# A change to a kernel

A Trainium2 kernel in raw Bass. Each change is traced through the code before it is run; then its result is given, and at the end why.

## The inputs

From the reference program:

~~~python
D_MODEL = 1024
BATCH = 1
SEQ = 512
DEPTH = 1
HEAD_DIM = 64
ATTN_GROUPS = ((128, 1), (512, 4), (2048, 16))
HEADS_PER_GROUP = 4
N_ATTN_HEADS = HEADS_PER_GROUP * len(ATTN_GROUPS)
ATTN_WIDTH = N_ATTN_HEADS * HEAD_DIM
ATTN_OUT_WIDTH = HEADS_PER_GROUP * HEAD_DIM
CONV_WIDTH = D_MODEL
CONV_K = 3
N_BUCKETS = 32
MAX_DISTANCE = 2048
N_EXPERTS = 32
TOP_K = 4
D_EXPERT = D_MODEL
SWIGLU_LIMIT = 7.0
SWIGLU_ALPHA = 1.702
MOE_BLOCK = 128
EPS = 1e-6
IN_SPLITS = (CONV_WIDTH, CONV_WIDTH, CONV_WIDTH, ATTN_WIDTH, ATTN_WIDTH, ATTN_WIDTH, D_MODEL, D_MODEL)
IN_WIDTH = sum(IN_SPLITS)
IN_CUTS = tuple(int(c) for c in np.cumsum(IN_SPLITS)[:-1])
kernel_name = "hybrid_gated_conv_dilated_attn_moe"
_drawn_inputs = setup_inputs
def setup_inputs(seed: int = 0) -> dict:
    key = jax.random.key(seed)
    ks = jax.random.split(key, 20)
    f32 = jnp.float32
    nrm = lambda k, shape, scale: jax.random.normal(k, shape, f32) * scale
    return {
        "x": nrm(ks[0], (BATCH, SEQ, D_MODEL), 1.0),
        "norm1_g": 1.0 + nrm(ks[1], (DEPTH, D_MODEL), 0.01),
        "w_in": nrm(ks[2], (DEPTH, D_MODEL, IN_WIDTH), D_MODEL ** -0.5),
        "q_norm_g": 1.0 + nrm(ks[3], (DEPTH, HEAD_DIM), 0.01),
        "k_norm_g": 1.0 + nrm(ks[4], (DEPTH, HEAD_DIM), 0.01),
        "rel_bias": nrm(ks[5], (N_BUCKETS, N_ATTN_HEADS), 0.1),
        "conv_w": nrm(ks[6], (DEPTH, CONV_K, CONV_WIDTH), CONV_K ** -0.5),
        "w_branch_conv": nrm(ks[7], (DEPTH, CONV_WIDTH, D_MODEL), CONV_WIDTH ** -0.5),
        "w_branch_attn": nrm(ks[8], (DEPTH, ATTN_OUT_WIDTH, D_MODEL), ATTN_OUT_WIDTH ** -0.5),
        "w_out": nrm(ks[9], (DEPTH, D_MODEL, D_MODEL), D_MODEL ** -0.5),
        "norm2_g": 1.0 + nrm(ks[10], (DEPTH, D_MODEL), 0.01),
        "w_router": nrm(ks[11], (DEPTH, D_MODEL, N_EXPERTS), D_MODEL ** -0.5),
        "b_router": nrm(ks[12], (DEPTH, N_EXPERTS), 0.01),
        "w_gate_up": nrm(ks[13], (DEPTH, N_EXPERTS, D_MODEL, 2 * D_EXPERT), D_MODEL ** -0.5),
        "b_gate_up": nrm(ks[14], (DEPTH, N_EXPERTS, 2 * D_EXPERT), 0.01),
        "w_down": nrm(ks[15], (DEPTH, N_EXPERTS, D_EXPERT, D_MODEL), D_EXPERT ** -0.5),
        "b_down": nrm(ks[16], (DEPTH, N_EXPERTS, D_MODEL), 0.01),
    }
def setup_inputs(seed=0):
    import zlib
    import numpy as np
    out = dict(_drawn_inputs(seed))
    spreads = {}
    factors = {'q_norm_g': 6.342, 'k_norm_g': 8.0, 'rel_bias': 2.986, 'b_gate_up': 8.0, 'b_down': 8.0}
    for name, (base, spread) in spreads.items():
        noise = np.random.default_rng([zlib.crc32(name.encode()), seed]).standard_normal(out[name].shape)
        drawn = base * np.exp(spread * noise) if base else spread * noise
        out[name] = __import__('jax').numpy.asarray(drawn.astype(out[name].dtype))
    for name, factor in factors.items():
        out[name] = (out[name] * factor).astype(out[name].dtype)
    return out
~~~

## The kernel

This version passes the check below. Parts that the changes do not touch are left out, as marked.

~~~python
import math
from contextlib import ExitStack
import numpy as np
import concourse.bass as bass
from concourse import mybir
F32 = mybir.dt.float32
F32R = mybir.dt.float32r
BF16 = mybir.dt.bfloat16
U32 = mybir.dt.uint32
ALU = mybir.AluOpType
ACT = mybir.ActivationFunctionType
AX = mybir.AxisListType
P = 128
D = 1024
S = 512
NB = S // P
KD = D // P
# ... lines 18 to 23 left out
NE = 32
TOPK = 4
# ... lines 26 to 35 left out
MAXBLK = NE + MAXOVER
NCOL = MAXBLK + 1
OUT_OF_RANGE = 1 << 14
# ... lines 39 to 44 left out
C_ID, C_TRI, C_BLK, C_ONE, C_IOTA = 0, 128, 256, 384, 512
C_TOK, C_RMOD, C_SPARE, C_REC = 640, 644, 645, 646
NREC = NB * TOPK
# ... lines 48 to 94 left out
CPE = 12
# ... lines 96 to 160 left out
def hybrid_block(nc, x, norm1_g, w_in, q_norm_g, k_norm_g, rel_bias, conv_w, w_branch_conv,
                 w_branch_attn, w_out, norm2_g, w_router, b_router, w_gate_up, b_gate_up, w_down,
                 b_down, consts, buckets, out):
    ctx = ExitStack()
    with ctx:
        def sb(name, shape, dt=F32):
            return ctx.enter_context(nc.sbuf_tensor(name, shape, dt))
        def sem(name):
            return ctx.enter_context(nc.semaphore(name))
        vec_dram = nc.dram_tensor("toeplitz_vectors", (NH, (NSH + 2) * VEC), F32, kind="Internal").ap()
        h2_dram = nc.dram_tensor("expert_inputs", (S, D), F32, kind="Internal").ap()
        slot_dram = nc.dram_tensor("slot_records", (P * NCOL, 2), U32, kind="Internal").ap()
        ps = ctx.enter_context(nc.psum_tensor("ps", [P, 8, 512], F32))
# ... lines 174 to 180 stand in the diff
        ublk = sb("ublk", [P, NCOL + 2], U32)
        fill = sb("fill", [P, FILL])
        raw = sb("raw", [P, RAW, CH])
        w_hi = sb("w_hi", [P, UN, UH], F32R)
        w_lo = sb("w_lo", [P, UN, UH], F32R)
        zT = sb("zT", [P, 2, KD, S], F32R)
        oT = sb("oT", [P, 2, 2, S], F32R)
        r1 = sb("r1", [P, 4 * D])
        r2 = sb("r2", [P, 6 * D])
        r3 = sb("r3", [P, 9 * 512])
        work = sb("work", [P, 4 * D])
        with nc.sbuf_tensor("hT", [P, 2, KD, S], F32R) as hT:
            pass
        more_raw = sb("more_raw", [P, XRAW - RAW, CH])
        xT = sb("xT", [P, 2 * KD, P], F32R)
        ident = cst[:, C_ID:C_ID + P]
        ones = cst[:, C_ONE:C_ONE + P]
        xin = r1[:, :].rearrange("p (b d) -> p b d", b=NB)
        v_sb = r1[:, 0:NB * AW].rearrange("p (b d) -> p b d", b=NB)
        t1 = r1[:, :].rearrange("p (k s) -> p k s", k=KD)
# ... lines 201 to 208 stand in the diff
        bk_sb = r2[0:BUCKETS + 1, 0:(NSH + 2) * VEC]
        vec_sb = r2[0:NH, (NSH + 2) * VEC:2 * (NSH + 2) * VEC]
        g2b = r2[:, 4 * D:5 * D]
        tail = r2[:, 4 * D:6 * D]
        oh = tail[:, 0:512].rearrange("p (a e) -> p a e", e=NE)
        ohk = tail[:, 0:512].rearrange("p (b k e) -> p b k e", b=NB, k=TOPK)
        msk = tail[:, 512:640].rearrange("p (b e) -> p b e", b=NB)
        k4 = tail[:, 640:768].rearrange("p (b e) -> p b e", b=NB)
        gmat = tail[:, 768:896].rearrange("p (b e) -> p b e", b=NB)
        sg1 = tail[:, 896:1024].rearrange("p (b e) -> p b e", b=NB)
        lgt = tail[:, 1024:1152].rearrange("p (b e) -> p b e", b=NB)
        r16 = tail[:, 1152:1152 + NREC]
# ... lines 221 to 224 left out
        idx8 = tail[:, 1792:1824].bitcast(U32).rearrange("p (b k) -> p b k", b=NB)
# ... lines 226 to 234 left out
        bpart = r3[0:3 * NE, 0:D].bitcast(BF16)
        braw = r3[0:3 * NE, D:3 * D]
        btmp = r3[0:3 * NE, 3 * D:4 * D].bitcast(BF16)
        lgT = r3[0:NE, D + MAXBLK * P // 2:D + MAXBLK * P // 2 + S]
        sel = r3[0:3 * NE, D:D + MAXBLK * P // 2].bitcast(BF16).rearrange("p (g n) -> p g n", n=P)
        cu = work[:, 0:1024].rearrange("p (m s) -> p m s", m=2)
        yv = work[:, 1024:2048].rearrange("p (m s) -> p m s", m=2)
        prob = work[:, 2048:2816]
        pT = work[:, 2816:3584]
        relm = work[0:BUCKETS + 1, 3584:3584 + NH]
        stage = work[0:34 + KD, 3600:3728]
# ... lines 246 to 252 stand in the diff
        ov2 = work[:, 3584:3584 + MAXOVER * NE].rearrange("p (j e) -> p j e", e=NE)
        xTh, xTl = xT[:, 0:KD], xT[:, KD:2 * KD]
        aT = oT[:, :, :, :].rearrange("p a b (c n) -> p (a b c) n", n=P)
        aTh, aTl = aT[:, 0:KD], aT[:, KD:2 * KD]
        bk_A, bk_B, bk_D, bk_T = 0, 2, 4, 6
        x_in = [sem(f"x_in{b}") for b in range(NB)]
# ... lines 259 to 299 left out
        down_bias_in, gates_ok, gT_pe, gT_ok, down_bias_pe, x2_biased = [
            sem(n) for n in ("down_bias_in", "gates_ok", "gT_pe", "gT_ok", "down_bias_pe", "x2_biased")]
# ... lines 302 to 305 left out
        column_ok = sem("column_ok")
        hot_ok = sem("hot_ok")
        turned_pe = sem("turned_pe")
# ... lines 309 to 320 left out
        BEGIN, ACT0, ACT1, ROWS0, ROWS1 = range(5)
        FIRST_ROWS = 3
        def tile(g, which):
            return 4 * g + (1 + which)
        def hi_tile(g, which):
            return 4 * g + which
        def unit_base(g):
            return UF if isinstance(g, int) and g == 0 else UPE * g + (UF - 8)
# ... lines 329 to 335 left out
        def front_source(c):
            name, i = CHUNKS[c]
            cols = slice(256 * i, 256 * i + 256)
# ... lines 339 to 376 left out
        def _(sp):
            sp.dma_start(bk_sb, buckets).then_inc(bk_in, 16)
            sp.dma_start(relm[0:BUCKETS, :], rel_bias).then_inc(bk_in, 16)
            sp.dma_start(cst[:, :], consts).then_inc(c_in, 16)
# ... lines 381 to 404 left out
            for c in range(RAW, NF):
# ... lines 406 to 410 left out
                if CHUNKS[c] == ("wo", 3):
                    sp.wait_ge(merged_ok, KD)
                    for b in range(NB):
                        sp.dma_start(x2[:, b, :], x_v[:, b, :]).then_inc(x2_in, 16)
                    sp.dma_start(g2b, bass.AP(
                        norm2_g.tensor, norm2_g.offset, [[0, P], [1, D]])).then_inc(g2_in, 16)
                    sp.dma_start(wr_sb, w_router[0].rearrange("(k p) e -> p k e", p=P)).then_inc(wr_in, 16)
                    sp.dma_start(br_sb, bass.AP(b_router.tensor, b_router.offset, [[0, P], [1, NE]])).then_inc(wr_in, 16)
            def load_expert(g, c, e, first=False, what=None):
                dst, slot, _ = expert_raw(g, c)
                if not first:
                    sp.wait_ge(split_lo, unit_base(g) + (2 * c - 2 * XRAW + 2))
                c = c if what is None else what
                if c < 8:
                    half, k0 = c // 4, 2 * (c % 4)
                    src = w_gate_up[0][bass.ds(e, 1)].rearrange("o (p k) (s n) -> p (o k s) n", p=P, s=2)[
                        :, 2 * k0:2 * k0 + 4, 512 * half:512 * half + 512]
                    dst = dst.rearrange("p (a n) -> p a n", a=4)
                else:
                    half, k0 = (c - 8) // 2, 2 * (c % 2)
                    src = w_down[0][bass.ds(e, 1)].rearrange("o (h p k) n -> p (o h) k n", h=2, p=P)[
# ... lines 432 to 439 left out
                load_expert(0, c, 0, first=True)
            sp.wait_ge(h2_ok, NB)
            for b in range(NB):
                sp.dma_start(h2_v[:, b, :], h2[:, b, :]).then_inc(h2_out, 16)
            for c in range(XRAW, 8):
# ... lines 445 to 451 stand in the diff
            sp.wait_ge(over_ok, 1)
            sp.wait_ge(blocks_ok, 2)
            nblk = sp.value_load(ublk[0:1, NCOL:NCOL + 1], min_val=NE, max_val=MAXBLK)
            with sp.If(nblk > NE):
                with sp.Fori(NE, nblk) as g:
                    e = sp.value_load(ublk[0:1, bass.ds(g, 1)], min_val=0, max_val=NE - 1)
                    before = sp.value_load(ublk[0:1, bass.ds(g - 1, 1)], min_val=0, max_val=NE - 1)
                    for c in range(CPE):
                        load_expert(g, c, e if c < 8 else before)
            last_e = sp.value_load(ublk[0:1, bass.ds(nblk - 1, 1)], min_val=0, max_val=NE - 1)
            for c in range(4):
                load_expert(nblk, c, last_e, what=8 + c)
        @block.tensor
        def _(pe):
# ... lines 466 to 483 left out
            pe.transpose(ps[:, 7, 0:34 + KD], stage, ident[0:34 + KD, 0:34 + KD]).then_inc(pe_small, 1)
# ... lines 485 to 488 left out
            for k in range(KD):
                for b in range(NB):
                    last = pe.transpose(ps[:, k, P * b:P * b + P], xin[:, b, P * k:P * k + P], ident)
# ... lines 492 to 581 left out
            for kind, n in STEPS:
# ... lines 583 to 588 left out
                elif kind == "S":
# ... lines 590 to 595 left out
            for k in range(KD):
                for b in range(NB):
                    last = pe.transpose(ps[:, k, P * b:P * b + P], x2[:, b, P * k:P * k + P], ident)
# ... lines 599 to 609 left out
            for b in range(NB):
                last = pe.transpose(ps[:, 1, NE * b:NE * b + NE], lgT[:, P * b:P * b + P], ident[0:NE, 0:NE])
            last.then_inc(logit_rows_pe, 1)
            pe.wait_ge(chosen_ok, 1)
            pe.matmul(ps[:, 1, 0:P], cst[:, C_TRI:C_TRI + P], msk.rearrange("p b e -> p (b e)"),
                      start=True, stop=False)
            for c in range(NB - 1):
                later = NB - 1 - c
                last = pe.matmul(ps[:, 1, NE * (c + 1):P].rearrange("p (b e) -> p b e", b=later), ones,
                                 msk[:, c:c + 1, :].to_broadcast([P, later, NE]), start=False, stop=(c == NB - 2))
            last.then_inc(ranks_pe, 1)
# ... lines 621 to 630 stand in the diff
            pe.matmul(ps[:, 3, 0:NE], nb_all, cst[0:NE, C_TRI:C_TRI + NE], start=True, stop=True)
            pe.matmul(ps[:, 3, NE:2 * NE], nb_all, cst[0:NE, C_TRI:C_TRI + NE], start=True, stop=False)
            pe.matmul(ps[:, 3, NE:2 * NE], nb_all, ident[0:NE, 0:NE], start=False, stop=True).then_inc(offsets_pe, 1)
            def turn_rows(half):
                for k in range(4):
                    last = pe.transpose(ps[:, bk_T + half, P * k:P * k + P],
                                        xs[:, 4 * half + k::KD], ident)
                last.then_inc(turned_pe, 1)
            def turn_act(half):
                for k in range(4):
                    last = pe.transpose(ps[:, bk_T + half, P * k:P * k + P], act[:, half, k::4], ident)
                last.then_inc(turned_pe, 1)
# ... lines 643 to 647 left out
            nblk = pe.value_load(ublk[0:1, NCOL:NCOL + 1], min_val=NE, max_val=MAXBLK)
            def gate_up(g, j):
# ... lines 650 to 652 left out
                pe.wait_ge(split_lo, unit_base(g) + (j + 1))
                if k == 0:
                    for s in range(2):
                        pe.matmul(ps[:, base + s, :], sel[:, bass.ds(g, 1), :],
                                  bpart[:, D * s + 512 * half:D * s + 512 * half + 512],
                                  start=True, stop=False)
                for s in range(2):
                    c = slice(512 * s, 512 * s + 512)
# ... lines 661 to 663 left out
            def down(g, pos, k):
                wh, wl = expert_unit(0, pos), expert_unit(1, pos)
                pe.wait_ge(split_lo, unit_base(g) + (pos + 1))
                for s in range(2):
                    c = slice(512 * s, 512 * s + 512)
                    last = three(ps[:, bk_D + s, :], aTh[:, k, :], aTl[:, k, :], wh[:, c], wl[:, c],
                                 k == 0, k == KD - 1)
                last.then_inc(used, 1)
            def next_rows(g, half):
                if half == 0:
                    pe.wait_ge(xs_in, 16 * g + 32)
# ... lines 675 to 704 stand in the diff
                pe.wait_ge(turned_read, tile(g, BEGIN))
                for j in range(16):
                    if j == 8:
                        pe.wait_ge(act_ok, 2 * g + 1)
                    gate_up(g, j)
                    if j == 1:
# ... lines 711 to 716 left out
                pe.wait_ge(turned_read, tile(g, ACT1))
# ... lines 718 to 723 left out
            pe.wait_ge(turned_read, tile(nblk, BEGIN))
            pe.wait_ge(act_ok, 2 * nblk)
            turn_act(0)
            pe.wait_ge(act_ok, 2 * nblk + 1)
            turn_act(1)
            pe.wait_ge(y_ok, 2 * nblk)
            pe.wait_ge(turned_read, tile(nblk, ACT1))
            for k in range(KD):
                down(nblk, k, k)
        @block.scalar
        def _(sc):
# ... lines 735 to 741 left out
            for b in range(NB):
# ... lines 743 to 745 left out
                nc.scalar.activation(work[:, 0:D] if b % 2 == 0 else work[:, D:2 * D], xin[:, b, :], ACT.Square,
                                     accum_out=stat[:, b:b + 1]).then_inc(ssq, 1)
            sc.wait_ge(ssq, NB)
            nc.scalar.activation(stat[:, 4:8], stat[:, 0:4], ACT.Sqrt, scale=1.0 / D,
# ... lines 750 to 848 left out
            def split_expert(g, c):
                chunk, slot, nth = expert_raw(g, c)
                sc.wait_ge(xraw_in[slot], 16 * nth)
                sc.wait_ge(used, unit_base(g) + (2 * c - XUN + 2))
                nc.scalar.activation(expert_pair(0, c), chunk, ACT.Copy).then_inc(split_hi, 2)
            sc.wait_ge(sum_ok, 1)
            nc.scalar.activation(stat[:, 16:20], stat[:, 12:16], ACT.Sqrt, scale=1.0 / D,
# ... lines 856 to 860 left out
            for c in range(3):
                split_expert(0, c)
# ... lines 863 to 867 left out
            for c in range(3, XUN // 2):
                split_expert(0, c)
            for half in range(2):
                sc.wait_ge(turned_pe, 2 + half)
                nc.scalar.activation(xTh[:, 4 * half:4 * half + 4, :],
                                     ps[:, bk_T + half, :].rearrange("p (k n) -> p k n", n=P),
                                     ACT.Copy).then_inc(turned_hi, 1)
            sc.wait_ge(blocks_ok, 2)
            nblk = sc.value_load(ublk[0:1, NCOL:NCOL + 1], min_val=NE, max_val=MAXBLK)
            def turned(g, which, dst, bank):
                sc.wait_ge(turned_pe, tile(g, which))
                nc.scalar.activation(dst, ps[:, bank, :].rearrange("p (k n) -> p k n", n=P),
                                     ACT.Copy).then_inc(turned_hi, 1)
            def sigmoid(g, half):
                sc.wait_ge(used, unit_base(g) + (8 * half + 8))
# ... lines 883 to 888 left out
            def store_y(g, units, stored):
                sc.wait_ge(used, units)
                sc.wait_ge(rows_free, stored)
                sc.wait_ge(row_column_ok, stored)
                for s in range(2):
                    nc.scalar.activation(ysb[:, 512 * s:512 * s + 512], ps[:, bk_D + s, :],
                                         ACT.Copy, scale=uix[:, 2:3].bitcast(F32)).then_inc(y_ok, 1)
            for c in range(XUN // 2, 8):
# ... lines 897 to 910 stand in the diff
                        turned(g, ACT1, aTh[:, 4:8, :], bk_T + 1)
                    if c == 6:
                        sigmoid(g, 0)
                    if c == 10:
# ... lines 915 to 926 stand in the diff
            links = [0]
            def link(ins):
                links[0] += 1
                ins.then_inc(chain, 1)
                ve.wait_ge(chain, links[0])
# ... lines 932 to 938 left out
            nc.vector.memset(uix[:, :], 0).then_inc(ix_set, 1)
# ... lines 940 to 942 left out
            nc.vector.tensor_copy(slots[:, :, 0], cst[:, C_SPARE:C_SPARE + 1].to_broadcast([P, NCOL + 2])
                                  ).then_inc(records_ok, 1)
            nc.vector.tensor_copy(rec[:, :, 0], cst[:, C_REC:C_END]).then_inc(records_ok, 1)
            ve.wait_ge(pe_small, 1)
            link(nc.vector.tensor_copy(small[:, :], ps[:, 7, 0:34 + KD]))
            nc.vector.tensor_scalar(small[:, 32:33], small[:, 32:33], DH ** -0.5, None, ALU.mult).then_inc(small_rd, 1)
            ve.wait_ge(rstd_s, 1)
            link(nc.vector.reciprocal(stat[:, 4:8], stat[:, 4:8]))
            for b in range(NB):
                nc.vector.tensor_scalar(xin[:, b, :], xin[:, b, :], stat[:, 4 + b:5 + b], None,
                                        ALU.mult).then_inc(xn_ok, 1)
# ... lines 954 to 956 left out
            for k in range(KD):
                ve.wait_ge(hi_ok, k + 1)
                nc.vector.scalar_tensor_tensor(hT[:, 1, k, :], ps[:, k, :], small[:, k:k + 1],
                                               hT[:, 0, k, :].bitcast(F32), ALU.mult,
                                               ALU.subtract).then_inc(freed["dve"], 1)
            def convolve(m, t):
                u, y = cu[:, m, :], yv[:, m, :]
                tap = [small[:, 8 + KD * i + t:9 + KD * i + t] for i in range(3)]
                link(nc.vector.tensor_scalar(y, u, tap[2], None, ALU.mult))
                def add(dst, src, w):
                    link(nc.vector.scalar_tensor_tensor(dst, src, w, dst, ALU.mult, ALU.add))
                add(y[:, P:S], u[:, 0:S - P], tap[1])
                add(y[:, 1:P], u[:, S - P:S - 1], tap[1])
                add(y[:, 2 * P:S], u[:, 0:S - 2 * P], tap[0])
                y2, u2 = [a.rearrange("p (b n) -> p b n", b=NB) for a in (y, u)]
                nc.vector.scalar_tensor_tensor(y2[:, 0:2, 1:P], u2[:, 2:4, 0:P - 1], tap[0], y2[:, 0:2, 1:P],
                                               ALU.mult, ALU.add).then_inc(conv_ok, 1)
            for kind, n in STEPS:
                if kind == "unit":
# ... lines 976 to 982 left out
                    if name in ("v", "wo"):
                        for b in range(NB):
# ... lines 985 to 989 left out
                            else:
# ... lines 991 to 994 left out
                                nc.vector.tensor_tensor(dst, src, dst, ALU.add).then_inc(freed["dve"], 1)
                        continue
                    for m in range(2):
                        t = 2 * i + m
                        if name == "cx":
# ... lines 1000 to 1002 left out
                            nc.vector.tensor_tensor(cu[:, m, :], cu[:, m, :], ps[:, EVENTS[ev][2], :],
                                                    ALU.mult).then_inc(freed["dve"], 1)
# ... lines 1005 to 1009 left out
                        if name == "cb":
# ... lines 1011 to 1013 left out
                            nc.vector.tensor_tensor(yv[:, m, :], yv[:, m, :], ps[:, EVENTS[ev][2], :],
                                                    ALU.mult).then_inc(freed["dve"], 1)
# ... lines 1016 to 1018 left out
                        if name == "wbc":
# ... lines 1020 to 1024 left out
                            nc.vector.tensor_tensor(t1[:, t, :], cu[:, m, :], ps[:, EVENTS[ev][2], :],
                                                    ALU.mult).then_inc(freed["dve"], 1)
                        if name == "ga":
                            ve.wait_ge(freed["act"], FREED[EV[("ga", t)]][1])
                            link(nc.vector.tensor_tensor(cu[:, m, :], cu[:, m, :], ya[:, t, :], ALU.mult))
                            nc.vector.tensor_tensor(cu[:, m, :], cu[:, m, :], t1[:, t, :], ALU.add).then_inc(merged_ok, 1)
# ... lines 1031 to 1033 left out
                elif kind == "ss":
# ... lines 1035 to 1045 left out
                    nc.vector.scalar_tensor_tensor(dst, a, g, b, ALU.mult, ALU.mult).then_inc(freed["dve"], 1)
                elif kind == "M":
# ... lines 1048 to 1057 left out
                    nc.vector.tensor_reduce(stat[:, 10:11], prob, AX.X, ALU.max).then_inc(logits_ok, 1)
                    ve.wait_ge(logits_ok, n + 1)
                    nc.vector.tensor_scalar(stat[:, 8:9], stat[:, 10:11], -1.0, None, ALU.mult).then_inc(negmax_ok, 1)
# ... lines 1061 to 1072 left out
            def split_expert(g, c):
                chunk, _, _ = expert_raw(g, c)
                ve.wait_ge(split_hi, unit_base(g) + (2 * c + 2))
                nc.vector.tensor_tensor(expert_pair(1, c), chunk, expert_pair(0, c).bitcast(F32),
                                        ALU.subtract).then_inc(split_lo, 2)
            ve.wait_ge(ssq, NB + 4 * NB)
            nc.vector.tensor_reduce(stat[:, 12:16], stat[:, 32:32 + 4 * NB].rearrange("p (b i) -> p b i", b=NB),
                                    AX.X, ALU.add).then_inc(sum_ok, 1)
            def half_turned(k):
                ve.wait_ge(h2T_pe, k + 1)
                nc.vector.tensor_scalar(h2T[:, k, :], ps[:, k, :], small[:, 34 + k:35 + k], None,
                                        ALU.mult).then_inc(h2T_d, 1)
# ... lines 1085 to 1091 left out
            for b in range(NB):
                nc.vector.scalar_tensor_tensor(h2[:, b, :], x2[:, b, :], stat[:, 16 + b:17 + b], g2b,
                                               ALU.mult, ALU.mult).then_inc(h2_ok, 1)
# ... lines 1095 to 1103 left out
            link(nc.vector.tensor_scalar(idxf[:, :, 0:TOPK], idx8[:, :, 0:TOPK], 1.0, None, ALU.add))
            for b in range(NB):
                nc.vector.tensor_tensor(ohk[:, b], idxf[:, b, 0:TOPK].unsqueeze(2).to_broadcast([P, TOPK, NE]),
                                        cst[:, C_IOTA:C_IOTA + NE].unsqueeze(1).to_broadcast([P, TOPK, NE]),
                                        ALU.is_equal)
            nc.vector.tensor_tensor(gate, top8[:, :, 0:TOPK], top8[:, :, 0:1].to_broadcast([P, NB, TOPK]),
                                    ALU.subtract).then_inc(top4_ok, 1)
            ve.wait_ge(top4_ok, 1)
            nc.vector.tensor_reduce(msk, ohk.rearrange("p b k e -> p b e k"), AX.X, ALU.add).then_inc(chosen_ok, 1)
            ve.wait_ge(ranks_pe, 1)
            ve.wait_ge(chosen_ok, 1)
            link(nc.vector.scalar_tensor_tensor(sg1, ps[:, 1, 0:P].rearrange("p (b e) -> p b e", b=NB), 1.0, msk,
                                                ALU.add, ALU.mult))
            def gates():
                ve.wait_ge(gate_exp_ok, 1)
                link(nc.vector.tensor_reduce(stat[:, 20:24], gate, AX.X, ALU.add))
                link(nc.vector.reciprocal(stat[:, 20:24], stat[:, 20:24]))
                link(nc.vector.tensor_tensor(gate, gate, stat[:, 20:24].unsqueeze(2).to_broadcast([P, NB, TOPK]),
                                             ALU.mult))
                nc.vector.tensor_copy(rec[:, :, 1].bitcast(F32).rearrange("p (b k) -> p b k", b=NB),
                                      gate).then_inc(records_ok, 1)
            def gates_by_expert():
                for b in range(NB):
                    last = nc.vector.tensor_tensor(ohk[:, b], ohk[:, b],
                                                   gate[:, b, :].unsqueeze(2).to_broadcast([P, TOPK, NE]), ALU.mult)
                link(last)
                nc.vector.tensor_reduce(gmat, ohk.rearrange("p b k e -> p b e k"), AX.X, ALU.add).then_inc(gates_ok, 1)
            def place_records():
                for b in range(NB):
                    last = nc.vector.tensor_tensor(byoff[:, b], ohk[:, b],
                                                   off32.unsqueeze(1).to_broadcast([P, TOPK, NE]), ALU.mult)
                link(last)
                link(nc.vector.tensor_reduce(o16, byoff.rearrange("p b k e -> p (b k) e"), AX.X, ALU.add))
                e16 = idxf[:, :, 0:TOPK]
                o16v, q16v = [t.rearrange("p (b k) -> p b k", b=NB) for t in (o16, q16[:, 0, :])]
                link(nc.vector.tensor_tensor(o16v, o16v, e16, ALU.subtract))
                for i in range(3):
                    last = nc.vector.tensor_scalar(q16[:, i, :], r16, (i + 1) * P + 0.5, None, ALU.is_gt)
                link(last)
                link(nc.vector.scalar_tensor_tensor(o16, o16, float(NE + 1), q16[:, 0, :], ALU.add, ALU.mult))
                link(nc.vector.tensor_tensor(o16v, o16v, e16, ALU.add))
                link(nc.vector.tensor_tensor(q16[:, 1, :], q16[:, 1, :], q16[:, 2, :], ALU.add))
                link(nc.vector.tensor_tensor(o16, o16, q16[:, 1, :], ALU.add))
                link(nc.vector.tensor_tensor(q16[:, 1, :], q16[:, 1, :], q16[:, 0, :], ALU.add))
# ... lines 1148 to 1161 stand in the diff
            link(nc.vector.tensor_scalar(nbk[:, 2:3], ps[0:NE, 2, 0:1], 3 * P + 0.5, None, ALU.is_gt))
            link(nc.vector.tensor_tensor(nbk[:, 0:1], nbk[:, 0:1], nbk[:, 1:2], ALU.add))
# ... lines 1164 to 1171 stand in the diff
            link(nc.vector.tensor_copy(inc32, ps[:, 3, NE:2 * NE]))
            nc.vector.tensor_scalar(ublk[:, NCOL + 1:NCOL + 2], ps[:, 3, 2 * NE - 1:2 * NE], float(NE - 1), None,
# ... lines 1174 to 1188 stand in the diff
                ve.wait_ge(used, unit_base(g) + (8 * half + 8))
                ve.wait_ge(act_ok, 2 * g + (half + 1))
                nc.vector.tensor_scalar(u1b, ps[:, bk_A + 2 * half + 1, :], LIMIT, -LIMIT, ALU.min,
                                        ALU.max).then_inc(up_clamped, 1)
            def activate(g, half):
                ve.wait_ge(sigmoid_ok, 2 * g + (half + 1))
                nc.vector.scalar_tensor_tensor(sgb, ps[:, bk_A + 2 * half, :], LIMIT, sgb, ALU.min,
                                               ALU.mult).then_inc(gate_up_ok, 1)
                ve.wait_ge(up_clamped, 2 * g + (half + 1))
                ve.wait_ge(gate_up_ok, 2 * g + (half + 1))
                ve.wait_ge(turned_pe, tile(g, ACT0 + half))
                nc.vector.scalar_tensor_tensor(act[:, half, :], u1b, 1.0, sgb, ALU.add,
                                               ALU.mult).then_inc(act_ok, 1)
            def turned(g, which, hi, lo, bank):
                ve.wait_ge(turned_hi, hi_tile(g, which))
# ... lines 1204 to 1214 stand in the diff
                if c == 3:
# ... lines 1216 to 1235 stand in the diff
                    if c == 3:
                        turned(g, ACT1, aTh[:, 4:8, :], aTl[:, 4:8, :], bk_T + 1)
                    if c == 6:
                        clamp_up(g, 0)
                    if c == 7:
                        activate(g, 0)
                    if c == 10:
                        clamp_up(g, 1)
# ... lines 1244 to 1254 stand in the diff
            def link(ins):
                links[0] += 1
                ins.then_inc(pchain, 1)
                gp.wait_ge(pchain, links[0])
            gp.sem_inc(rows_free, 2)
            gp.sem_inc(row_column_ok, 1)
            gp.wait_ge(bias_in, 16 * 3)
            gp.wait_ge(c_in, 16)
# ... lines 1263 to 1268 left out
            gp.wait_ge(bias_parts_ok, 1)
            link(nc.gpsimd.tensor_scalar(
                sel[:, 0:NE, :], cst[0:3 * NE, C_IOTA:C_IOTA + NE].unsqueeze(2).to_broadcast([3 * NE, NE, P]),
                cst[0:3 * NE, C_RMOD:C_RMOD + 1], None, ALU.is_equal))
            gp.wait_ge(h2_out, 16 * NB)
# ... lines 1274 to 1287 stand in the diff
            for n in range(NREC):
                nc.gpsimd.indirect_dma_start(
                    out=slot_dram, out_offset=bass.IndirectOffsetOnAxis(ap=record_at[:, n:n + 1], axis=0),
                    in_=rec[:, n, :], in_offset=None).then_inc(slots_out, 16)
            gp.wait_ge(slots_out, 16 * NREC)
            gp.dma_start(slots[:, 2:NCOL + 2, :], slot_dram.rearrange("(p c) i -> p c i", p=P)).then_inc(slots_in, 16)
            jrow = cst[:, C_IOTA:C_IOTA + MAXOVER].unsqueeze(2).to_broadcast([P, MAXOVER, NE])
            erow = cst[:, C_IOTA:C_IOTA + NE].unsqueeze(1).to_broadcast([P, MAXOVER, NE])
            off_b = off32.unsqueeze(1).to_broadcast([P, MAXOVER, NE])
            inc_b = inc32.unsqueeze(1).to_broadcast([P, MAXOVER, NE])
            over = slice(NE, MAXBLK)
            def total(dst, src):
                w = NE
                while w > 2:
                    w //= 2
                    link(nc.gpsimd.tensor_tensor(src[:, :, 0:w], src[:, :, 0:w], src[:, :, w:2 * w], ALU.add))
                link(nc.gpsimd.tensor_tensor(dst, src[:, :, 0], src[:, :, 1], ALU.add))
            def over_experts():
# ... lines 1306 to 1309 left out
                link(nc.gpsimd.tensor_tensor(ov1, ov1, ov2, ALU.mult))
                link(nc.gpsimd.tensor_tensor(ov2, ov1, erow, ALU.mult))
                link(nc.gpsimd.tensor_copy(eb[:, 0:NE], cst[:, C_IOTA:C_IOTA + NE]))
                link(nc.gpsimd.memset(eb[:, MAXBLK:NCOL], 1.0))
                total(eb[:, over], ov2)
            def over_selectors():
                link(nc.gpsimd.tensor_scalar(sel[:, over, :], eb[0:3 * NE, over].unsqueeze(2).to_broadcast(
                    [3 * NE, MAXOVER, P]), cst[0:3 * NE, C_RMOD:C_RMOD + 1], None, ALU.is_equal))
                link(nc.gpsimd.tensor_scalar(eb, eb, 1.0, -1.0, ALU.max, ALU.add))
                nc.gpsimd.tensor_copy(ublk[:, 0:NCOL], eb).then_inc(over_ok, 1)
                gp.wait_ge(over_ok, 1)
            gp.wait_ge(blocks_ok, 2)
# ... lines 1322 to 1330 stand in the diff
                gp.wait_ge(y_ok, earlier)
                nc.gpsimd.tensor_copy(uix[:, 1:3], slots[:, bass.ds(g, 1), :].rearrange("p o i -> p (o i)")
                                      ).then_inc(row_column_ok, 1)
                gp.wait_ge(y_ok, outputs)
                gp.wait_ge(row_column_ok, g)
                gp.sem_inc(gp_step, 1)
                nc.gpsimd.indirect_dma_start(
                    out=out, out_offset=bass.IndirectOffsetOnAxis(ap=uix[:, 1:2], axis=0),
                    in_=ysb, in_offset=None, compute_op=ALU.add).then_inc(y_out, 16)
            def stored(blocks):
# ... lines 1341 to 1349 stand in the diff
            gather_next(1)
            over_selectors()
            gp.wait_ge(out_set, 16 * (NB + 1))
            with gp.Fori(1, but_one) as before:
                g = before + 1
                scatter(g, 2 * before, 2 * before + 2)
                gather_next(g)
                stored(before)
            scatter(nblk, 2 * but_one, 2 * nblk)
            stored(but_one)
            scatter(nblk + 1, 2 * nblk, 2 * nblk + 2)
            gp.wait_ge(y_out, 16 * nblk)
INS = ["x", "norm1_g", "w_in", "q_norm_g", "k_norm_g", "rel_bias", "conv_w", "w_branch_conv", "w_branch_attn",
       "w_out", "norm2_g", "w_router", "b_router", "w_gate_up", "b_gate_up", "w_down", "b_down"]
def kernel(**inputs):
# ... lines 1365 to 1374 left out
    args.append(nc.dram_tensor("out", (S + P, D), F32, kind="ExternalOutput").ap())
    hybrid_block(nc, *args)
    r = run_bass_kernel_spmd(nc, [arrays], core_ids=[0])
    return r.results[0]["out"][0:S].reshape(1, S, D)
~~~

## The check

Each version is built for the chip and then run in the instruction-level simulator with its race detector on. The run must end, and the outputs must be finite and agree with the reference within bounds. A version can fail by a data race, a semaphore race, a deadlock, NaN or inf, wrong values, a read of memory that it has not written, or a refusal by the build. The simulator fills memory that was never written with NaN and refuses most reads of bytes that still belong to an earlier tile.

## Change 1, to the kernel above

~~~diff
--- before.py
+++ after.py
@@ -174,7 +174,7 @@
         cst = sb("cst", [P, C_END])
         small = sb("small", [P, 34 + KD])
         stat = sb("stat", [P, 32 + 4 * NB])
-        uix = sb("uix", [P, 3], U32)
+        uix = sb("uix", [P, 4], U32)
         rec = sb("rec", [P, NREC, 2], U32)
         record_at = sb("record_at", [P, NREC], U32)
         slots = sb("slots", [P, NCOL + 2, 2], U32)
@@ -201,8 +201,8 @@
         h2 = xin
         xs = r1[:, 0:D]
         ysb = r1[:, D:2 * D]
-        bdn = r1[0:NE, 2 * D:3 * D]
-        gT = r1[0:NE, 3 * D:3 * D + S]
+        bdn = r1[:, 2 * D:3 * D]
+        gT = r1[:, 3 * D:3 * D + P]
         qk = r2[:, :].rearrange("p (j s) -> p j s", j=2 * QT)
         ya = r2[:, 0:4 * D].rearrange("p (k s) -> p k s", k=KD)
         x2 = r2[:, 0:4 * D].rearrange("p (b d) -> p b d", b=NB)
@@ -246,7 +246,7 @@
         h2T = work[:, :].rearrange("p (k s) -> p k s", k=KD)
         act = work[:, 0:1024].rearrange("p (m n) -> p m n", m=2)
         g1b, u1b, sgb = work[:, 1024:1536], work[:, 1536:2048], work[:, 2048:2560]
-        hot = work[:, 2560:3072].rearrange("p (b n) -> p b n", b=NB)
+        hot = work[:, 2560:3584].rearrange("p (e b n) -> p e b n", e=2, b=NB)
         byexp = work[:, 0:512].rearrange("p (b k e) -> p b k e", b=NB, k=TOPK)
         byoff = work[:, 512:1024].rearrange("p (b k e) -> p b k e", b=NB, k=TOPK)
         ov1 = work[:, 3072:3072 + MAXOVER * NE].rearrange("p (j e) -> p j e", e=NE)
@@ -445,7 +445,8 @@
                 load_expert(0, c, 0)
             sp.wait_ge(h2T_pe, KD)
             sp.wait_ge(h2_out, 16 * NB)
-            sp.dma_start(bdn, b_down[0]).then_inc(down_bias_in, 16)
+            for b in range(NB):
+                sp.dma_start(bdn[NE * b:NE * b + NE, :], b_down[0]).then_inc(down_bias_in, 16)
             with sp.Fori(1, NE) as g:
                 for c in range(CPE):
                     load_expert(g, c, g if c < 8 else g - 1)
@@ -621,10 +622,11 @@
             for b in range(NB):
                 last = pe.matmul(ps[0:NE, 2, 0:1], msk[:, b, :], ones[:, 0:1], start=(b == 0), stop=(b == NB - 1))
             last.then_inc(ranks_pe, 1)
-            pe.wait_ge(hot_ok, NB)
-            for b in range(NB):
-                last = pe.matmul(ps[:, bk_T, 0:1], hot[:, b, :], cst[:, C_TOK + b:C_TOK + b + 1],
-                                 start=(b == 0), stop=(b == NB - 1))
+            for e in range(2):
+                pe.wait_ge(hot_ok, e + 1)
+                for b in range(NB):
+                    last = pe.matmul(ps[:, bk_T, e:e + 1], hot[:, e, b, :], cst[:, C_TOK + b:C_TOK + b + 1],
+                                     start=(b == 0), stop=(b == NB - 1))
             last.then_inc(turned_pe, 1)
             pe.wait_ge(blocks_ok, 1)
             nb_all = nbk[:, 3:4].to_broadcast([NE, P])
@@ -675,30 +677,24 @@
                     pe.wait_ge(turned_read, FIRST_ROWS if isinstance(g, int) and g == 0 else tile(g, ACT1))
                 turn_rows(half)
             pe.wait_ge(turned_read, FIRST_ROWS)
-            def down_bias(b):
-                bank = bk_D if b % 2 == 0 else bk_T
-                for n in range(2):
-                    last = pe.matmul(ps[:, bank + n, :], gT[:, P * b:P * b + P],
-                                     bdn[:, 512 * n:512 * n + 512], start=True, stop=True)
+            def down_bias(n):
+                for b in range(NB):
+                    last = pe.matmul(ps[:, bk_D + b, :], gT[NE * b:NE * b + NE, :],
+                                     bdn[NE * b:NE * b + NE, 512 * n:512 * n + 512], start=True, stop=True)
                 last.then_inc(down_bias_pe, 1)
             for j in range(16):
                 gate_up(0, j)
                 if j == 3:
                     pe.wait_ge(gates_ok, 1)
-                    for b in range(NB):
-                        last = pe.transpose(ps[0:NE, bk_D, P * b:P * b + P], gmat[:, b, :], ident)
-                    last.then_inc(gT_pe, 1)
-                if j == 6:
+                    pe.transpose(ps[:, bk_D, 0:P], gmat.rearrange("p b e -> p (b e)"), ident).then_inc(gT_pe, 1)
+                if j == 7:
                     pe.wait_ge(gT_ok, 1)
-                    pe.wait_ge(down_bias_in, 16)
+                    pe.wait_ge(down_bias_in, 16 * NB)
                     down_bias(0)
+                if j == 11:
+                    pe.wait_ge(x2_biased, 1)
                     down_bias(1)
-                if j == 9:
-                    pe.wait_ge(x2_biased, 1)
-                    down_bias(2)
-                    pe.wait_ge(x2_biased, 2)
-                    down_bias(3)
-            pe.wait_ge(x2_biased, NB)
+            pe.wait_ge(x2_biased, 2)
             next_rows(0, 0)
             next_rows(0, 1)
             with pe.Fori(1, nblk) as g:
@@ -897,14 +893,15 @@
                 split_expert(0, c)
                 if c == 6:
                     sigmoid(0, 0)
+            split_expert(1, 0)
+            split_expert(1, 1)
             turned(0, ROWS0, xTh[:, 0:4, :], bk_T)
             turned(0, ROWS1, xTh[:, 4:8, :], bk_T + 1)
             sigmoid(0, 1)
             with sc.Fori(1, nblk) as g:
-                for c in range(CPE):
+                store_y(g, unit_base(g), g)
+                for c in range(2, CPE):
                     split_expert(g, c)
-                    if c == 1:
-                        store_y(g, unit_base(g), g)
                     if c == 2:
                         turned(g, ACT0, aTh[:, 0:4, :], bk_T)
                     if c == 3:
@@ -915,12 +912,13 @@
                         sigmoid(g, 1)
                         turned(g, ROWS0, xTh[:, 0:4, :], bk_T)
                 turned(g, ROWS1, xTh[:, 4:8, :], bk_T + 1)
-            for c in range(4):
-                split_expert(nblk, c)
-                if c == 0:
-                    turned(nblk, ACT0, aTh[:, 0:4, :], bk_T)
-                    turned(nblk, ACT1, aTh[:, 4:8, :], bk_T + 1)
-                    store_y(nblk, unit_base(nblk), nblk)
+                split_expert(g + 1, 0)
+                split_expert(g + 1, 1)
+            turned(nblk, ACT0, aTh[:, 0:4, :], bk_T)
+            turned(nblk, ACT1, aTh[:, 4:8, :], bk_T + 1)
+            store_y(nblk, unit_base(nblk), nblk)
+            split_expert(nblk, 2)
+            split_expert(nblk, 3)
             store_y(nblk, unit_base(nblk) + 8, nblk + 1)
         @block.vector
         def _(ve):
@@ -1148,14 +1146,10 @@
                 link(nc.vector.scalar_tensor_tensor(r16, q16[:, 1, :], -float(P), r16, ALU.mult, ALU.add))
                 link(nc.vector.scalar_tensor_tensor(o16, r16, float(NCOL), o16, ALU.mult, ALU.add))
                 nc.vector.tensor_scalar(record_at[:, :], o16, -float(NCOL + 1), None, ALU.add).then_inc(places_ok, 1)
-            for b in range(NB):
-                nc.vector.tensor_scalar(hot[:, b, :], cst[:, C_IOTA:C_IOTA + P], sg1[:, b, 0:1], None,
+            for e in range(2):
+                nc.vector.tensor_tensor(hot[:, e], cst[:, C_IOTA:C_IOTA + P].unsqueeze(1).to_broadcast([P, NB, P]),
+                                        sg1[:, :, e:e + 1].to_broadcast([P, NB, P]),
                                         ALU.is_equal).then_inc(hot_ok, 1)
-            for b in range(NB):
-                last = nc.vector.tensor_tensor(byexp[:, b], ohk[:, b],
-                                               sg1[:, b, :].unsqueeze(1).to_broadcast([P, TOPK, NE]), ALU.mult)
-            link(last)
-            link(nc.vector.tensor_reduce(r16, byexp.rearrange("p b k e -> p (b k) e"), AX.X, ALU.add))
             ve.wait_ge(ranks_pe, 2)
             link(nc.vector.tensor_scalar(nbk[:, 0:1], ps[0:NE, 2, 0:1], P + 0.5, None, ALU.is_gt))
             link(nc.vector.tensor_scalar(nbk[:, 1:2], ps[0:NE, 2, 0:1], 2 * P + 0.5, None, ALU.is_gt))
@@ -1164,8 +1158,13 @@
             nc.vector.tensor_tensor(nbk[:, 3:4], nbk[:, 0:1], nbk[:, 2:3], ALU.add).then_inc(blocks_ok, 1)
             ve.wait_ge(turned_pe, 1)
             ve.wait_ge(ix_set, 1)
-            nc.vector.tensor_scalar(uix[:, 0:1], ps[:, bk_T, 0:1], float(OUT_OF_RANGE), None,
+            nc.vector.tensor_scalar(uix[:, 0:4:3], ps[:, bk_T, 0:2], float(OUT_OF_RANGE), None,
                                     ALU.add).then_inc(turned_read, 1)
+            for b in range(NB):
+                last = nc.vector.tensor_tensor(byexp[:, b], ohk[:, b],
+                                               sg1[:, b, :].unsqueeze(1).to_broadcast([P, TOPK, NE]), ALU.mult)
+            link(last)
+            link(nc.vector.tensor_reduce(r16, byexp.rearrange("p b k e -> p (b k) e"), AX.X, ALU.add))
             split_expert(0, 1)
             ve.wait_ge(offsets_pe, 1)
             nc.vector.tensor_copy(off32, ps[:, 3, 0:NE])
@@ -1174,15 +1173,15 @@
                                     ALU.add)
             nc.vector.tensor_scalar(ublk[:, NCOL:NCOL + 1], ps[:, 3, 2 * NE - 1:2 * NE], float(NE), None,
                                     ALU.add).then_inc(blocks_ok, 1)
-            place_records()
-            gates()
-            split_expert(0, 2)
             for half in range(2):
                 ve.wait_ge(turned_hi, half + 1)
                 dst = xTl[:, 4 * half:4 * half + 4, :]
                 nc.vector.tensor_tensor(dst, ps[:, bk_T + half, :].rearrange("p (k n) -> p k n", n=P),
                                         xTh[:, 4 * half:4 * half + 4, :].bitcast(F32),
                                         ALU.subtract).then_inc(turned_read, 1)
+            split_expert(0, 2)
+            place_records()
+            gates()
             ve.wait_ge(blocks_ok, 2)
             nblk = ve.value_load(ublk[0:1, NCOL:NCOL + 1], min_val=NE, max_val=MAXBLK)
             def clamp_up(g, half):
@@ -1204,11 +1203,10 @@
                 nc.vector.tensor_tensor(lo, ps[:, bank, :].rearrange("p (k n) -> p k n", n=P), hi.bitcast(F32),
                                         ALU.subtract).then_inc(turned_read, 1)
             ve.sem_inc(act_ok, 1)
-            def add_down_bias(b):
-                bank = bk_D if b % 2 == 0 else bk_T
-                ve.wait_ge(down_bias_pe, b + 1)
-                nc.vector.tensor_tensor(x2[:, b, :], x2[:, b, :],
-                                        ps[:, bank:bank + 2, :].rearrange("p a n -> p (a n)"),
+            def add_down_bias(n):
+                ve.wait_ge(down_bias_pe, n + 1)
+                cols = slice(512 * n, 512 * n + 512)
+                nc.vector.tensor_tensor(x2[:, :, cols], x2[:, :, cols], ps[:, bk_D:bk_D + NB, :],
                                         ALU.add).then_inc(x2_biased, 1)
             for c in range(3, 8):
                 split_expert(0, c)
@@ -1216,20 +1214,21 @@
                     gates_by_expert()
                 if c == 4:
                     ve.wait_ge(gT_pe, 1)
-                    nc.vector.tensor_copy(gT, ps[0:NE, bk_D, :]).then_inc(gT_ok, 1)
+                    nc.vector.tensor_copy(gT, ps[:, bk_D, 0:P]).then_inc(gT_ok, 1)
                 if c == 6:
+                    add_down_bias(0)
+                if c == 7:
                     clamp_up(0, 0)
                     activate(0, 0)
-                    add_down_bias(0)
                     add_down_bias(1)
-            add_down_bias(2)
-            add_down_bias(3)
+            split_expert(1, 0)
+            split_expert(1, 1)
             turned(0, ROWS0, xTh[:, 0:4, :], xTl[:, 0:4, :], bk_T)
             turned(0, ROWS1, xTh[:, 4:8, :], xTl[:, 4:8, :], bk_T + 1)
             clamp_up(0, 1)
             activate(0, 1)
             with ve.Fori(1, nblk) as g:
-                for c in range(CPE):
+                for c in range(2, CPE):
                     split_expert(g, c)
                     if c == 2:
                         turned(g, ACT0, aTh[:, 0:4, :], aTl[:, 0:4, :], bk_T)
@@ -1244,11 +1243,12 @@
                         turned(g, ROWS0, xTh[:, 0:4, :], xTl[:, 0:4, :], bk_T)
                         activate(g, 1)
                 turned(g, ROWS1, xTh[:, 4:8, :], xTl[:, 4:8, :], bk_T + 1)
-            for c in range(4):
-                split_expert(nblk, c)
-                if c == 0:
-                    turned(nblk, ACT0, aTh[:, 0:4, :], aTl[:, 0:4, :], bk_T)
-                    turned(nblk, ACT1, aTh[:, 4:8, :], aTl[:, 4:8, :], bk_T + 1)
+                split_expert(g + 1, 0)
+                split_expert(g + 1, 1)
+            turned(nblk, ACT0, aTh[:, 0:4, :], aTl[:, 0:4, :], bk_T)
+            turned(nblk, ACT1, aTh[:, 4:8, :], aTl[:, 4:8, :], bk_T + 1)
+            split_expert(nblk, 2)
+            split_expert(nblk, 3)
         @block.gpsimd
         def _(gp):
             links = [0]
@@ -1274,14 +1274,16 @@
             gp.wait_ge(h2T_pe, KD)
             nc.gpsimd.memset(xs, 0.0).then_inc(xs_set, 1)
             last_token = gp.to_reg(S - 1)
-            def gather():
+            def gather(col=0):
                 nc.gpsimd.indirect_dma_start(
                     out=xs, out_offset=None, in_=h2_dram,
-                    in_offset=bass.IndirectOffsetOnAxis(ap=uix[:, 0:1], axis=0),
+                    in_offset=bass.IndirectOffsetOnAxis(ap=uix[:, col:col + 1], axis=0),
                     bounds_check=last_token, oob_is_err=False).then_inc(xs_in, 16)
             gp.wait_ge(xs_set, 1)
             gp.wait_ge(turned_read, 1)
             gather()
+            gp.wait_ge(turned_pe, FIRST_ROWS)
+            gather(3)
             gp.wait_ge(places_ok, 1)
             gp.wait_ge(records_ok, 3)
             gp.wait_ge(slots_set, 16)
@@ -1322,9 +1324,9 @@
             nblk = gp.value_load(ublk[0:1, NCOL:NCOL + 1], min_val=NE, max_val=MAXBLK)
             but_one = gp.value_load(ublk[0:1, NCOL + 1:NCOL + 2], min_val=NE - 1, max_val=MAXBLK - 1)
             def gather_next(g):
-                gp.wait_ge(turned_pe, FIRST_ROWS if isinstance(g, int) and g == 0 else tile(g, BEGIN))
+                gp.wait_ge(turned_pe, tile(g, BEGIN))
                 nc.gpsimd.tensor_copy(uix[:, 0:1], slots[:, bass.ds(g + 3, 1), 0]).then_inc(column_ok, 1)
-                gp.wait_ge(column_ok, g + 1)
+                gp.wait_ge(column_ok, g)
                 gp.sem_inc(gp_step, 1)
                 gather()
             def scatter(g, earlier, outputs):
@@ -1341,9 +1343,8 @@
                 gp.wait_ge(y_out, 16 * blocks)
                 gp.sem_inc(rows_free, 1)
             gp.wait_ge(slots_in, 16)
-            gather_next(0)
             over_experts()
-            gp.wait_ge(x2_biased, NB)
+            gp.wait_ge(x2_biased, 2)
             for b in range(NB):
                 gp.dma_start(out_v[:, b, :], x2[:, b, :]).then_inc(out_set, 16)
             gp.dma_start(out[S:S + P, :], x2[:, 0, :]).then_inc(out_set, 16)
~~~

### Trace

1. Hunks in order.
 - `uix` grows from 3 to 4 U32 columns.
 - `bdn` and `gT` in `r1` now span 128 partitions; `gT` is 128 columns wide.
 - `hot` doubles to `work[:, 2560:3584]`.
 - SP: four `b_down` loads, `down_bias_in` reaches 64.
 - PE: one-hot matmuls for experts 0 and 1 into bank 6, columns 0 and 1.
 - PE: one gate transpose into bank 4; `down_bias(n)` uses row tiles into banks 4 to 7, at j = 7 and 11.
 - ACT: splits (g+1, 0) and (g+1, 1) move to the end of block g; `store_y` opens the loop body.
 - VE: `hot` by `tensor_tensor`; two `uix` columns; `byexp`, `place_records`, `gates` later; bias added in column halves; splits moved likewise.
 - Pool: `gather(3)` replaces `gather_next(0)`; `column_ok` is one lower; `x2_biased` limit is 2.

2. `hot` space. Does `hot[:, 1]`, at 3072:3584, meet `ov1`, which starts at 3072? Pool writes `ov1` in `over_experts`, after `gp.wait_ge(turned_pe, FIRST_ROWS)`. The third increment of `turned_pe` follows both one-hot groups on PE, so the bytes are free. `h2T` covered all of `work`; VE has passed `ranks_pe`, after the logits, before writing `hot`. `act`, `u1b` and `sgb` end at 2560.

3. One-hot values. `iota` is compared elsewhere with index + 1, so it starts at 1. `sg1[:, b, e]` is rank + 1 for a chosen token. Row n of expert 1 receives its (n+1)th token, and `C_TOK` plus `OUT_OF_RANGE` gives the token or an out-of-range number. The records path puts rank r of expert 1 at `(r-1)*NCOL + 1`, partition r-1 of block 1: the same row. The source and output shapes are all [128, 4, 128].

4. Does `start=True` for e = 1 destroy column 0 of bank 6? The Trainium skill's PSUM page states that the first matmul of a group clears only the written bits of the bank, not data, and group 0 is finished. VE then only reads column 0. `hot_ok` is waited at 1 and 2, and VE increments it twice.

5. `uix[:, 0:4:3]` selects columns 0 and 3, two elements, against `ps[:, bk_T, 0:2]`. The output is in SBUF, with one PSUM input. The memset that `ix_set` reports covers all four columns. Later Pool writes touch columns 0 and 1:3, never 3.

6. `gather(3)`. The index is ready by `turned_read` 1. `xs` is overwritten after `turned_pe` 3 = 1 (one-hot) + 2 (row halves), so PE has read expert 0's rows. `xs_in` becomes 32, which `next_rows(0, 0)` awaits (`16 * g + 32`). `gather_next(1)` waits `turned_pe` 5, adds `column_ok` 1 and waits 1; g = 2 waits 2; the last trip waits g. The column 0 rewrite is behind the first gather's completion through PE. Skipped rows keep old `xs` data as they did with spare slots. The removed `gp_step` increment has no printed waiter.

7. Early cycle? Pool now waits for `turned_pe` 3 before the records. PE reaches it after `blocks_ok` 1, which VE gives before it waits for `turned_pe` 1, and after the gather. VE now waits for `turned_hi` before split (0, 2). ACT first does splits up to `XUN // 2 - 1`, at most 5, since `c == 6` lies in the next range. Chunk c needs an SP load awaiting split c - XRAW. Needing split 2 would require XRAW of at most 3. `more_raw` and `xT` (8 KiB) follow the freed 32 KiB `hT`, but the value of XRAW is in omitted lines. The printed `range(XRAW, 8)` does not settle it. The raw tile plus three chunks of 8 KiB that fit there suggests at least 4, so no cycle is shown.

8. Gates to bias. `gmat` as `(b e)` transposes to partition 32b+e, token column. `gT[32b:32b+32, :]` with `bdn` at the same partitions gives token by 512 outputs in bank 4+b. Row starts 0/32/64/96 are legal tile positions by the Trainium skill's TensorE page. Do row tiles collide? Each writes its own bank. One increment on the last matmul suffices, as that page has matmuls completing in order.

9. Bank lifetimes. Banks 6 and 7 were read by VE before `turned_read` 3, awaited by PE. Bank 4's transpose is read by VE before `gT_ok`. `down_bias(1)` waits for `x2_biased` 1, and `next_rows(0, 0)` follows `x2_biased` 2. VE's `x2[:, :, cols]` has shape [128, 4, 512], equal to `ps[:, 4:8, :]`. The ACT `store_y(1)` read of banks 4 and 5 follows `turned(0, ROWS0)`, itself behind `x2_biased` 2, so no two readers meet.

10. `bdn` writes 128 partitions over old `h2`. SP has waited `h2_out` 64. `gT` over h2's last block is written after PE's `gT_pe`, which descends from the first gather and Pool's `h2_out` wait. `down_bias_in` is waited at its full 64.

11. VE block 0. c = 4: `gT_pe` after unit 3. c = 6: `down_bias_pe` 1 after unit 7 (chunk 3). c = 7: split, clamp and activate; sigmoid (0, 0) on ACT precedes ACT split 7. Could that sigmoid need VE's later clamp? It would if it waited for `up_clamped`; its lines 883-888 are left out, but the printed clamp handles only the up bank, and `act_ok` 1 is given beforehand. `down_bias_pe` 2 needs units to 11 (chunk 5) and `x2_biased` 1, both available.

12. Early splits. `unit_base(1)` = UF+16 if UPE is 24. Split (1, 0) waits `used` UF+18-XUN. The unit slot depends only on c. Is the slot free? With XUN = 12, slot 0 would also hold unit 12 of block 0 and the wait UF+6 would be too weak. Twelve units at 4 KiB, high and low, need 96 KiB; fixed tiles take zT 32, hT's space 32, oT 8, r1 16, r2 24, r3 18, work 16, about 146 KiB of 208. Even with zT lent, 12 units do not fit. XUN = 8 divides 16 and 24, and the wait is UF+10, after units 8 and 9: exact. Split (1, 1) waits UF+12, unit 11, whose increment precedes PE's `x2_biased` wait. How `expert_raw` treats integer 1 is in omitted lines; `unit_base` tests for `g == 0`.

13. Loop. End of trip g: splits (g+1, 0/1) need `used` at most `unit_base(g+1) - 4`, already possible in trip g, since ROWS1 was turned first. The last trip, g = nblk-1, supplies (nblk, 0/1); the tail supplies 2 and 3, matching SP's four loads. SP reaches those after `over_ok`, which Pool gives early. `store_y(g)` before split (g, 2) waits `used` of finished block g-1, `rows_free` g and `row_column_ok` g. For g = 3, Pool's first trip needs `y_ok` 4 and `turned_pe` 9, both from earlier trips. No cycle.

14. Moved `byexp` still precedes `place_records`, which precedes `gates_by_expert` changing `ohk`. Bank 3 reads precede `turned_read` 2, so PE's later writes are safe.

15. Weighing: no fault is established. The riskiest new access is ACT's early write of expert 1's first weight units, closed by `sc.wait_ge(used, unit_base(g) + (2 * c - XUN + 2))` with eight unit slots. The omitted `expert_raw` and sigmoid lines leave some doubt. A pass is forecast.

Verdict before the run: it passes the check (chance of passing: 81 in 100).

### Result

The version passed the check. It also gave the right result on a Trainium2 chip.

## Why change 1 passed

A near version deadlocked:

~~~text
DeadlockException: Deadlock detected!
simulate(): machine quiescent with 8 timeline(s) still parked — deadlock:
  The program has branches, so an instruction said to be still to come may never run.
  Core 0: PL is stuck at I-6172 (DMACopy, kernel.py:1349): x2_biased (Sem180) is 2 and must be >= 4. Everything found on this core that adds to it has run; DVE I-5901 (TensorTensor, kernel.py:1209) is the last in program order.
  Core 0: ACT is stuck at I-4921 (Activation, kernel.py:875): turned_pe (Sem189) is 7 and must be >= 8. PE I-3796 (Matmult, kernel.py:643) adds 1 on each pass of its loop, and PE is stuck in that loop at I-3960; 5 more instructions would add to it.
[cut]
~~~

From that version to this one:

~~~diff
--- before.py
+++ after.py
@@ -1345,5 +1345,5 @@
             gp.wait_ge(slots_in, 16)
             over_experts()
-            gp.wait_ge(x2_biased, NB)
+            gp.wait_ge(x2_biased, 2)
             for b in range(NB):
                 gp.dma_start(out_v[:, b, :], x2[:, b, :]).then_inc(out_set, 16)
~~~

Four bias additions, one per token block, became two, one per column half. `add_down_bias(n)` is called with 0 and 1, and each call ends in `.then_inc(x2_biased, 1)`, so the final count is 2. An engine that waits on `x2_biased` for both additions must wait for exactly that. PE does so before `next_rows(0, 0)`, because the additions read the banks that it writes next, and Pool does so with `gp.wait_ge(x2_biased, 2)` before it copies the finished `x2` to `out`. A limit of 1 would leave the second column half unordered with that copy, and a limit above 2 can never be met.

The near version kept `gp.wait_ge(x2_biased, NB)`, with NB = 4. Its message gives the value as 2 with 4 required, says that everything found that adds to it has run, and names a DVE instruction as the last adder. Pool therefore never reaches `gather_next(1)`. `xs_in` stays at 32, while `next_rows(1, 0)` needs 16 + 32 = 48. That is likely where PE is parked. It fits ACT, which sees `turned_pe` at 7 = 1 + 2 + 2 + 2 and needs 8. In the kernel before the change four additions met the limit of NB.

The deciding rule, that a wait must not exceed the increments that will ever arrive, comes from the code's counts and the message.

The trace in hindsight. The forecast was right. The count that the near version got wrong was hardly examined: step 1 only notes "`x2_biased` limit is 2", and step 9 uses PE's wait. No step sets Pool's wait against the two increments, though steps 9 and 11 place both additions. Step 13 says that Pool gives `over_ok` "early" without noting that `over_selectors()` stands behind that wait. It names `row_column_ok` g as a wait, but for g = 3 it follows only Pool's first trip and leaves out that `row_column_ok` 3 comes from Pool's second trip, whose copy needs only `y_ok` 4. Step 7 (XRAW), step 11 (the sigmoid's waits) and step 12 (XUN = 8, `expert_raw`) rest on left-out lines or a guess. The pass settles that no deadlock or reported race follows from them in this run, but does not confirm those values.

To carry over. When a change alters how many times a semaphore is incremented, as when four block additions become two column-half additions, list every wait on it on every engine and set each limit against the new total.
